# A change to a kernel

A Trainium2 kernel in Tile. Each change is traced through the code before it is run; then its result is given, and at the end why.

## The inputs

From the reference program:

~~~python
D_MODEL = 1024
BATCH = 1
SEQ = 512
DEPTH = 1
GRID_W = 64
CTX_LEN = 256
RMS_EPS = 1e-6
SSD_HEAD_DIM = 64
SSD_WIDTH = D_MODEL
SSD_HEADS = SSD_WIDTH // SSD_HEAD_DIM
SSD_GROUPS = 2
SSD_STATE = 128
SSD_CONV = 3
SSD_CHUNK = 128
SSD_XBC = SSD_WIDTH + 2 * SSD_GROUPS * SSD_STATE
POOL_WINDOWS = (2, 4, 8, 16)
POOL_WIDTH = D_MODEL // 2
POOL_GROUP_DIM = POOL_WIDTH // len(POOL_WINDOWS)
NA_HEAD_DIM = 64
NA_WIDTH = D_MODEL // 2
NA_HEADS = NA_WIDTH // NA_HEAD_DIM
NA_KH = 8
NA_KW = 16
MIX_WIDTH = SSD_WIDTH + POOL_WIDTH + NA_WIDTH
IN_WIDTH = SSD_WIDTH + SSD_XBC + 2 * SSD_HEADS + POOL_WIDTH + 3 * NA_WIDTH
PEER_HEADS = 8
PEER_NKEYS = 128
PEER_EXPERTS = PEER_NKEYS * PEER_NKEYS
PEER_QDIM = 256
PEER_TOPK = 16
PEER_BLOCK = 128
kernel_name = 'hybrid_ssd_pool_natten_peer_dit'
_drawn_inputs = setup_inputs
def setup_inputs(seed: int = 0) -> dict:
    key = jax.random.key(seed)
    ks = jax.random.split(key, 24)
    L, D = DEPTH, D_MODEL
    nrm = lambda k, shape, s: jax.random.normal(k, shape, jnp.float32) * s
    dt0 = jnp.exp(jax.random.uniform(ks[9], (L, 2, SSD_HEADS), jnp.float32, math.log(1e-3), math.log(1e-1)))
    dt_bias = dt0 + jnp.log(-jnp.expm1(-dt0))
    return {
        'x': nrm(ks[0], (BATCH, SEQ, D), 1.0),
        'c': nrm(ks[1], (BATCH, D), 1.0),
        'ctx': nrm(ks[2], (BATCH, CTX_LEN, D), 1.0),
        'c_ctx': nrm(ks[3], (D,), 0.5),
        'ada_w': nrm(ks[4], (L, D, 6 * D), 0.5 * D ** -0.5),
        'ada_b': nrm(ks[5], (L, 6 * D), 0.01),
        'norm1_g': 1.0 + nrm(ks[6], (L, D), 0.01),
        'w_in': nrm(ks[7], (L, D, IN_WIDTH), D ** -0.5),
        'conv_w': nrm(ks[8], (L, SSD_CONV, SSD_XBC), SSD_CONV ** -0.5),
        'conv_b': nrm(ks[10], (L, SSD_XBC), 0.01),
        'a_log': jnp.log(jax.random.uniform(ks[11], (L, 2, SSD_HEADS), jnp.float32, 1.0, 16.0)),
        'dt_bias': dt_bias,
        'd_skip': 1.0 + nrm(ks[12], (L, SSD_HEADS), 0.1),
        'ssd_norm_g': 1.0 + nrm(ks[13], (L, SSD_WIDTH), 0.01),
        'pool_w': nrm(ks[14], (L, len(POOL_WINDOWS), POOL_GROUP_DIM, POOL_GROUP_DIM), POOL_GROUP_DIM ** -0.5),
        'pool_scale': 1.0 + nrm(ks[15], (L, POOL_WIDTH), 0.1),
        'na_rpb': nrm(ks[16], (L, NA_HEADS, 2 * NA_KH - 1, 2 * NA_KW - 1), 0.02),
        'w_out': nrm(ks[17], (L, MIX_WIDTH, D), MIX_WIDTH ** -0.5),
        'norm2_g': 1.0 + nrm(ks[18], (L, D), 0.01),
        'peer_wq': nrm(ks[19], (L, D, PEER_HEADS * PEER_QDIM), D ** -0.5),
        'peer_keys': nrm(ks[20], (L, PEER_HEADS, 2, PEER_NKEYS, PEER_QDIM // 2), (PEER_QDIM // 2) ** -0.5),
        'peer_u': nrm(ks[21], (L, PEER_EXPERTS, D), D ** -0.5),
        'peer_v': nrm(ks[22], (L, PEER_EXPERTS, D), PEER_TOPK ** -0.5),
        'final_g': 1.0 + nrm(ks[23], (D,), 0.01),
    }
def setup_inputs(seed=0):
    import zlib
    import numpy as np
    out = dict(_drawn_inputs(seed))
    spreads = {}
    factors = {'ctx': 3.932,
     'c_ctx': 3.865,
     'ada_b': 5.026,
     'norm1_g': 8.0,
     'conv_b': 64.0,
     'd_skip': 47.216,
     'ssd_norm_g': 64.0,
     'pool_scale': 3.921,
     'na_rpb': 64.0,
     'norm2_g': 64.0,
     'final_g': 34.655}
    for name, (base, spread) in spreads.items():
        noise = np.random.default_rng([zlib.crc32(name.encode()), seed]).standard_normal(out[name].shape)
        drawn = base * np.exp(spread * noise) if base else spread * noise
        out[name] = __import__('jax').numpy.asarray(drawn.astype(out[name].dtype))
    for name, factor in factors.items():
        out[name] = (out[name] * factor).astype(out[name].dtype)
    return out
~~~

## The kernel

This version passes the check below. Parts that the changes do not touch are left out, as marked.

~~~python
import numpy as np
from contextlib import ExitStack
import concourse.bass as bass
import concourse.tile as tile
from concourse import mybir
F32 = mybir.dt.float32
F32R = mybir.dt.float32r
F16 = mybir.dt.float16
I32 = mybir.dt.int32
U32 = mybir.dt.uint32
AF = mybir.ActivationFunctionType
ALU = mybir.AluOpType
AX = mybir.AxisListType
PSUM = bass.MemoryType.PSUM
P = 128
D = 1024
KB = D // P
SEQ = 512
CTX = 256
NTOK = SEQ + CTX
NX = SEQ // P
NT = NTOK // P
NH = 16
HD = 64
XBC0, DT0, PL0, Q0, K0, V0 = 1024, 2560, 2592, 3104, 3616, 4128
EPS = 1e-6
NEG = -3.0e38
MASKED = -1.0e30
TD = 384
TQ = 32
NQ = TD // TQ
GSCALE = 32768.0
WINDOWS = (2, 4, 8, 16)
KCOL = (0, 8, 24, 32)
KVAR = (0, 1, 1, 2)
C_ID, C_U, C_L, C_SU, C_SL, C_ONE, C_SEL = 0, 128, 256, 384, 512, 640, 768
NCST = C_SEL + 4 * 128
# ... lines 38 to 50 left out
def _poolcnt():
    t = np.arange(SEQ)
    out = np.zeros((4, SEQ), np.float32)
    for i, w in enumerate(WINDOWS):
        lo = np.clip(t - w // 2, 0, SEQ - 1)
        hi = np.clip(t + w - w // 2 - 1, 0, SEQ - 1)
        out[i] = 1.0 / (hi - lo + 1)
    return np.ascontiguousarray(np.broadcast_to(out.reshape(1, 4 * SEQ), (P, 4 * SEQ)))
def layout(i):
    f = {k: np.asarray(v) for k, v in i.items()}
    A = {}
# ... lines 62 to 84 left out
    A["rowv"] = np.broadcast_to(rows[None], (P, 80))
    A["rowg"] = np.broadcast_to(np.concatenate([f["norm2_g"][0], f["final_g"]])[None], (P, 2048))
    A["w_in"] = f["w_in"][0]
    wd = np.zeros((D, P), np.float32)
# ... lines 89 to 111 left out
SHAPES = {
    "x": (SEQ, D), "ctx": (CTX, D), "cc": (P, KB * 32), "ada_w": (D, 6 * D), "ada_b": (P, 1536),
    "colv": (P, 76), "rowv": (P, 80), "rowg": (P, 2048), "w_in": (D, 4640), "w_dt": (D, P),
    "w_out": (2048, D), "peer_wq": (D, 2048), "keys": (P, 2048), "pool_w": (P, 512),
    "nabias": (8, 3, P, 256), "peer_ut": (P, P, 8, P), "peer_uv": (P * P, 2 * D),
    "cst": (P, NCST), "pcnt": (P, 4 * SEQ),
}
NAHEAD = 52
AHEAD = [a for a in range(128) if a * NAHEAD % 128 < NAHEAD]
def build(tc, A, out, dbg=None):
    nc = tc.nc
    V, S, G, PE = nc.vector, nc.scalar, nc.gpsimd, nc.tensor
    dbg = dbg or {}
    def dump(name, ap):
        if name in dbg:
            nc.sync.dma_start(dbg[name], ap)
    class Pools:
        def __init__(self):
            self.st = ExitStack()
        def sb(self, name, bufs=1, side="left"):
            with tc.using_default_side(side):
                return self.st.enter_context(tc.tile_pool(name=name, bufs=bufs))
        def ps(self, name, bufs=1, side="left"):
            with tc.using_default_side(side):
                return self.st.enter_context(tc.tile_pool(name=name, bufs=bufs, space=PSUM))
        def close(self):
            self.st.close()
    def split(hi, lo, full, eng=None):
        S.activation(hi, full, AF.Copy)
        (eng or V).tensor_tensor(lo, full, hi.bitcast(F32), ALU.subtract)
    def mm3(ps, ah, al, bh, bl, start, stop):
        PE.matmul(ps, ah, bh, start=start, stop=False)
        PE.matmul(ps, ah, bl, start=False, stop=False)
        PE.matmul(ps, al, bh, start=False, stop=stop)
    def wstream(pools, tag, nraw, nspl, side):
        wr = pools.sb("wraw" + tag, bufs=nraw, side=side)
        ws = pools.sb("wspl" + tag, bufs=nspl, side=side)
        def load(src):
            raw = wr.tile([P, 1024], F32, name="wraw")
            nc.sync.dma_start(raw if len(src.shape) == 2 else raw.rearrange("p (k c) -> p k c", k=src.shape[1]), src)
            return raw
        def spl(raw, nk, eng=None):
            h = ws.tile([P, 1024], F32R, name="wh")
            l = ws.tile([P, 1024], F32R, name="wl")
            split(h, l, raw, eng)
            return h.rearrange("p (k c) -> p k c", k=nk), l.rearrange("p (k c) -> p k c", k=nk)
        return load, spl
    def kpc(src):
        return src.rearrange("(k p) c -> p k c", p=P)
    root = Pools()
    pers = root.sb("pers")
    cc = pers.tile([P, KB, 32], F32, name="cc")
    nc.sync.dma_start(cc, A["cc"].rearrange("p (k c) -> p k c", k=KB))
    cst = pers.tile([P, NCST], F32, name="cst")
    nc.scalar.dma_start(cst, A["cst"])
    ident = cst[:, C_ID:C_ID + P]
    U_in, L_in = cst[:, C_U:C_U + P], cst[:, C_L:C_L + P]
    SU, SL, ONE = cst[:, C_SU:C_SU + P], cst[:, C_SL:C_SL + P], cst[:, C_ONE:C_ONE + P]
    colv = pers.tile([P, 76], F32, name="colv")
    nc.scalar.dma_start(colv, A["colv"])
    rowv = pers.tile([P, 80], F32, name="rowv")
# ... lines 173 to 175 left out
    epsc = pers.tile([P, 1], F32, name="epsc")
    V.memset(epsc, EPS)
    mod = pers.tile([P, 2, 512], F32, name="mod")
    sc1T = pers.tile([P, 2, KB], F32, name="sc1T")
    sh1T = pers.tile([P, 2, KB], F32, name="sh1T")
    sc2T = pers.tile([P, KB], F32, name="sc2T")
    sh2T = pers.tile([P, KB], F32, name="sh2T")
# ... lines 183 to 185 left out
    mix_d = tc.dram_tile([16, P, SEQ], F32, name="mix_d")
    h_d = tc.dram_tile([SEQ, D], F32, name="h_d")
    gd_d = tc.dram_tile([NQ, P, P, TQ], F32, name="gd_d")
    act_d = tc.dram_tile([len(AHEAD), P, TD], F32, name="act_d")
    def rstd_of(pool, ssq, n, width):
        std = pool.tile([P, n], F32, name="std")
        S.activation(std, ssq, AF.Sqrt, bias=epsc, scale=1.0 / width)
        r = pool.tile([P, n], F32, name="rstd")
        V.reciprocal(r, std)
        return r
    nap = Pools()
    na1 = nap.sb("na1")
    kT = na1.tile([P, 4, NTOK], F32, name="kT")
    qT = na1.tile([P, 4, SEQ], F32, name="qT")
    vc = na1.tile([P, 2, 512], F32, name="vc")
    ssdp = Pools()
    si = ssdp.sb("ssdin", side="right")
    xsn = si.tile([P, NT, D], F32, name="xsn")
    Bn = si.tile([P, NT, 256], F32, name="Bn")
    BT = si.tile([P, 2, 770], F32, name="BT")
    CT = si.tile([P, 2, SEQ], F32, name="CT")
    dtn = si.tile([P, 2, NT, NH], F32, name="dtn")
    an = si.tile([P, 2, NT, NH], F32, name="an")
    gp = Pools()
    up = gp.sb("uT", side="right")
    uh = up.tile([P, KB, SEQ], F32R, name="uh")
    ul = up.tile([P, KB, SEQ], F32R, name="ul")
    wload, wspl = wstream(gp, "G", 4, 2, "right")
    psG = gp.ps("psG", bufs=6)
    psT = gp.ps("psT", bufs=2)
    ucp = Pools()
    upc = ucp.sb("uTc")
    uch = upc.tile([P, KB, CTX], F32R, name="uch")
    ucl = upc.tile([P, KB, CTX], F32R, name="ucl")
    ap_ = Pools()
    a1 = ap_.sb("a1")
    def ada_bank(bank, pool):
        adab = pool.tile([P, 512], F32, name="adab")
        nc.scalar.dma_start(adab, A["ada_b"][:, bank * 512:(bank + 1) * 512])
        ps = psG.tile([P, 512], F32, name="acc")
# ... lines 226 to 233 left out
        m = pool.tile([P, 512], F32, name="mod0") if bank == 0 else mod[:, bank - 1, :]
        V.tensor_tensor(m, ps, adab, ALU.add)
        pt = psT.tile([P, 4, P], F32, name="pt")
# ... lines 237 to 239 left out
    def jm(ap):
        return ap.rearrange("p (j m) -> p j m", j=2)
    xin = a1.tile([P, NT, D], F32, name="xin")
    ssq = a1.tile([P, NT], F32, name="ssq")
    for t in range(NT):
        src = A["x"][t * P:(t + 1) * P, :] if t < NX else A["ctx"][(t - NX) * P:(t - NX + 1) * P, :]
        nc.scalar.dma_start(xin[:, t, :], src)
    for t in range(NT):
        junk = a1.tile([P, D], F32, name="junk")
        S.activation(junk, xin[:, t, :], AF.Square, accum_out=ssq[:, t:t + 1])
    rs1 = rstd_of(a1, ssq, NT, D)
    for t in range(NT):
        V.tensor_scalar(xin[:, t, :], xin[:, t, :], rs1[:, t:t + 1], None, ALU.mult)
# ... lines 253 to 256 left out
    for cond, t0, n in ((0, 0, NX), (1, NX, NT - NX)):
        for kb in range(KB):
            pt = psT.tile([P, 4, P], F32, name="pt")
            for j in range(n):
                PE.transpose(pt[:, j, :], xin[:, t0 + j, kb * P:(kb + 1) * P], ident)
            uf = a1.tile([P, 512], F32, name="uf", bufs=2)
# ... lines 263 to 265 left out
            if cond == 0:
                split(uh[:, kb, :], ul[:, kb, :], uf)
            else:
                split(uch[:, kb, :], ucl[:, kb, :], uf[:, :w])
    for nm, ap in (("uh", uh), ("ul", ul), ("uch", uch), ("ucl", ucl)):
        dump(nm, ap.bitcast(F32))
    ap_.close()
    def projT(src, with_ctx=True):
        h, l = wspl(wload(kpc(src)), KB)
        px = psG.tile([P, 512], F32, name="acc")
        pc = psG.tile([P, 512], F32, name="acc") if with_ctx else None
# ... lines 277 to 288 left out
    def projN(c0, nt):
        accs = [psG.tile([P, 512], F32, name="acc") for _ in range(nt)]
        for kk in range(4):
# ... lines 292 to 294 left out
            for t in range(nt):
                for k2 in range(2):
                    k = kk * 2 + k2
                    ah_, al_, tx = (uh, ul, t) if t < NX else (uch, ucl, t - NX)
                    mm3(accs[t], ah_[:, k, tx * P:(tx + 1) * P], al_[:, k, tx * P:(tx + 1) * P],
                        h[:, k2, :], l[:, k2, :], k == 0, k == KB - 1)
        return accs
    cvp = Pools()
    tp = cvp.sb("tmpC", bufs=2, side="right")
    px, pc = projT(A["w_dt"])
    dts = tp.tile([P, NTOK], F32, name="dts", bufs=1)
    S.activation(dts[:, :SEQ], px, AF.Copy)
    S.activation(dts[:, SEQ:], pc[:, :CTX], AF.Copy)
    dtx = tp.tile([P, 2, NT, NH], F32, name="dtx", bufs=1)
    def dir_bc(ap, n):
        return ap.rearrange("p (d h) -> p d h", d=2).unsqueeze(2).broadcast_to([P, 2, n, NH])
    for t0, n in ((0, NX), (NX, NT - NX)):
        pt = psT.tile([P, 4, P], F32, name="pt")
# ... lines 313 to 317 left out
    t1, t2, t3 = (tp.tile([P, 2 * NT * NH], F32, name=nm, bufs=1) for nm in ("sp1", "sp2", "sp3"))
    V.scalar_tensor_tensor(t1, sx, -1.0, sx, ALU.mult, ALU.max)
    S.activation(t1, t1, AF.Exp, scale=-1.0)
# ... lines 321 to 329 left out
    ah = tp.tile([P, 32], F32, name="ah", bufs=1)
# ... lines 331 to 335 left out
    for i in range(2):
        xp = tp.tile([P, 772], F32, name=f"xp{i}", bufs=1)
# ... lines 338 to 340 left out
    for cb in range(12):
# ... lines 342 to 345 left out
        c1 = tp.tile([P, 770], F32, name="c1")
# ... lines 347 to 352 left out
        sT = tp.tile([P, 770], F32, name="sT") if cb < 8 else BT[:, cb - 8, :]
        S.activation(sT, c1, AF.Silu)
        dst = xsn[:, :, cb * P:(cb + 1) * P] if cb < 8 else Bn[:, :, (cb - 8) * P:(cb - 7) * P]
        pt = psT.tile([P, 4, P], F32, name="pt")
        for j in range(4):
            PE.transpose(pt[:, j, :], sT[:, j * P:(j + 1) * P], ident)
        V.tensor_copy(dst[:, 0:4, :], pt)
        pt = psT.tile([P, 4, P], F32, name="pt")
# ... lines 361 to 365 left out
    dump("CT", CT)
    cvp.close()
    for b in range(4):
        px, pc = projT(A["w_in"][:, K0 + b * P:K0 + (b + 1) * P])
        S.activation(kT[:, b, :SEQ], px, AF.Copy)
        S.activation(kT[:, b, SEQ:], pc[:, :CTX], AF.Copy)
    kvp = Pools()
    tv = kvp.sb("tmpV", bufs=2, side="right")
    for t, acc in enumerate(projN(V0, NT)):
        if t < NX:
            vt = tv.tile([P, 512], F32, name="vt")
            V.tensor_copy(vt, acc)
            nc.scalar.dma_start(v_d[t * P:(t + 1) * P, :], vt)
        else:
            V.tensor_copy(vc[:, t - NX, :], acc)
    ucp.close()
    plp = Pools()
    pl1 = plp.sb("pl1")
    pl2 = plp.sb("pl2", bufs=2)
    def ada_rest():
        for r in ada_bank(1, pl1):
            if r is not None:
                V.tensor_copy(jm(sh2T), r[:, 2:4, :, 0])
            yield
        for r in ada_bank(2, pl1):
            if r is not None:
                V.scalar_tensor_tensor(jm(sc2T), r[:, 0:2, :, 0], 1.0, jm(n2g), ALU.add, ALU.mult)
            yield
    ada = ada_rest()
    pend = []
    pw = pl1.tile([P, 4, P], F32, name="pw")
    nc.scalar.dma_start(pw, A["pool_w"].rearrange("p (w t) -> p w t", w=4))
    LP = SEQ + 16
    def pool_out(b, src, dst):
        pp = psG.tile([P, 512], F32, name="acc")
        PE.matmul(pp, pw[:, b, :], src[:, 8:520], start=True, stop=True)
        S.activation(dst[:, 8:520], pp, AF.Copy, scale=pscale[:, b:b + 1])
        nc.scalar.dma_start(mix_d[8 + b], dst[:, 8:520])
    for b in range(4):
        pcnt = pl2.tile([P, SEQ], F32, name="pcnt")
# ... lines 406 to 408 left out
        pl = pl2.tile([P, LP], F32, name="pl")
# ... lines 410 to 412 left out
        a, bb = pl2.tile([P, LP], F32, name="pa"), pl2.tile([P, LP], F32, name="pb")
# ... lines 414 to 422 left out
        if len(pend) > 1:
            pool_out(*pend.pop(0))
    for b in range(4):
        px, _ = projT(A["w_in"][:, Q0 + b * P:Q0 + (b + 1) * P], False)
        next(ada, None)
        if pend and b:
            pool_out(*pend.pop(0))
        V.tensor_scalar(qT[:, b, :].rearrange("p (g r c) -> p r g c", g=4, c=16),
                        px.rearrange("p (r g c) -> p r g c", g=4, c=16), HD ** -0.5, None, ALU.mult)
    for half in range(2):
        for t, acc in enumerate(projN(half * 512, NX)):
            zt = tv.tile([P, 512], F32, name="zt")
# ... lines 435 to 438 left out
    dump("mod", mod)
    plp.close()
    kvp.close()
    gp.close()
    natp = Pools()
    nat = natp.sb("na2", bufs=2)
    mixN = natp.sb("na3").tile([P, 4, SEQ], F32, name="mixN")
    mp = Pools()
    m1 = mp.sb("m1", side="right")
    m2 = mp.sb("m2", bufs=2, side="right")
    psM = mp.ps("psM", bufs=3)
    psT = mp.ps("psT2", bufs=2)
    psY = mp.ps("psY", bufs=1)
    HC = NT * NH
    af = an[:, 0].rearrange("p t h -> p (t h)")
    ab = an[:, 1].rearrange("p t h -> p (t h)")
    def decay(mask, mov, nm):
        ps = psM.tile([P, 512], F32, name="mm")
        PE.matmul(ps[:, :HC], mask, mov, start=True, stop=True)
        d = m1.tile([P, NT, NH], F32, name=nm)
        S.activation(d.rearrange("p t h -> p (t h)"), ps[:, :HC], AF.Exp)
        return d
# ... lines 461 to 465 left out
    def hbc(ap):
        return ap.unsqueeze(2).broadcast_to([P, ap.shape[1], HD])
    def hv(ap):
        return ap.rearrange("p (h q) -> p h q", q=HD)
    def step(prev, c, w, to, nxt):
        xd = m2.tile([P, D], F32, name="xd")
# ... lines 472 to 474 left out
        for g in range(2):
            gs = slice(g * 512, (g + 1) * 512)
            ps = psM.tile([P, 512], F32, name="mm")
            PE.matmul(ps, Bn[:, c, g * P:(g + 1) * P], xd[:, gs], start=True, stop=True)
            if prev is None:
                S.activation(nxt[:, gs], ps, AF.Copy)
            else:
                V.tensor_tensor(nxt[:, gs], nxt[:, gs], ps, ALU.add)
    SB = m1.tile([P, 4, D], F32, name="SB")
    state = {}
    def ssd_ctx():
        sa = m2.tile([P, D], F32, name="sfw")
        step(None, 5, enB, toB, sa)
        step(sa, 4, enB, toB, SB[:, 3, :])
        sf = m2.tile([P, D], F32, name="sfw")
        step(None, 4, enF, toF, sf)
        state["f"] = m2.tile([P, D], F32, name="sfw")
        step(sf, 5, enF, toF, state["f"])
        for c in (3, 2, 1):
            step(SB[:, c, :], c, enB, toB, SB[:, c - 1, :])
    def hb(ap):
        return ap.unsqueeze(2).broadcast_to([P, 4, P])
    def mb(ap):
        return ap.unsqueeze(1).broadcast_to([P, 4, P])
    def ssd_chunk(c):
        sf = state["f"]
        ct = slice(c * P, (c + 1) * P)
        cbU, cbL = [], []
        for g in range(2):
            ps = psM.tile([P, 512], F32, name="mm")
            PE.matmul(ps[:, :P], BT[:, g, ct], CT[:, g, ct], start=True, stop=True)
            u_ = m2.tile([P, P], F32, name=f"cbU{g}")
            l_ = m2.tile([P, P], F32, name=f"cbL{g}")
# ... lines 508 to 511 left out
        y = m2.tile([P, D], F32, name="y")
        G.tensor_tensor(hv(y), hv(xsn[:, c, :]), hbc(rowv[:, 64:80]), ALU.mult)
        zt = m2.tile([P, D], F32, name="ztl", bufs=1)
        nc.sync.dma_start(zt, zs_d[ct, :])
        for g in range(2):
            gs = slice(g * 512, (g + 1) * 512)
            yd = psY.tile([P, 512], F32, name=f"yd{g}")
            for hq in range(2):
                h0 = g * 8 + hq * 4
                hs = slice(h0, h0 + 4)
                mf = m2.tile([P, 4, P], F32, name="mf")
                G.tensor_tensor(mf, mb(U_in), hb(an[:, 0, c, hs]), ALU.mult)
                mbk = m2.tile([P, 4, P], F32, name="mbk")
                G.tensor_tensor(mbk, mb(L_in), hb(an[:, 1, c, hs]), ALU.mult)
                ps = psM.tile([P, 512], F32, name="mm")
                PE.matmul(ps, SU, mf.rearrange("p a b -> p (a b)"), start=True, stop=False)
                PE.matmul(ps, SL, mbk.rearrange("p a b -> p (a b)"), start=False, stop=True)
                ee = m2.tile([P, 4, P], F32, name="ee")
                S.activation(ee.rearrange("p a b -> p (a b)"), ps, AF.Exp)
                t1 = m2.tile([P, 4, P], F32, name="t1")
                t2 = m2.tile([P, 4, P], F32, name="t2")
                G.tensor_tensor(t1, mb(cbU[g]), hb(dtn[:, 0, c, hs]), ALU.mult)
                G.tensor_tensor(t2, mb(cbL[g]), hb(dtn[:, 1, c, hs]), ALU.mult)
                V.tensor_tensor(t1, t1, t2, ALU.add)
                V.tensor_tensor(t1, t1, ee, ALU.mult)
# ... lines 537 to 540 left out
            for st, dec in ((sf, inF), (SB[:, c, :], inB)):
                ps = psM.tile([P, 512], F32, name="mm")
                PE.matmul(ps, CT[:, g, ct], st[:, gs], start=True, stop=True)
                tmp = m2.tile([P, 512], F32, name="ytmp")
# ... lines 545 to 547 left out
        if c < 3:
            state["f"] = m2.tile([P, D], F32, name="sfw")
            step(sf, c, enF, toF, state["f"])
        if "yraw" in dbg:
            nc.sync.dma_start(dbg["yraw"][ct, :], y)
        V.tensor_tensor(y, y, zt, ALU.mult)
        sq = m2.tile([P, 1], F32, name="ysq")
        S.activation(zt, y, AF.Square, accum_out=sq)
        rs = rstd_of(m2, sq, 1, D)
        V.tensor_scalar(y, y, rs, None, ALU.mult)
        for q4 in range(2):
            b4 = slice(q4 * 4, q4 * 4 + 4)
            pt = psT.tile([P, 4, P], F32, name="pt")
            for j in range(4):
                b = q4 * 4 + j
                PE.transpose(pt[:, j, :], y[:, b * P:(b + 1) * P], ident)
            ft = m2.tile([P, 4, P], F32, name="ft")
            V.tensor_tensor(ft, pt, sng[:, b4].unsqueeze(2).broadcast_to([P, 4, P]), ALU.mult)
            nc.scalar.dma_start(mix_d[b4, :, ct].rearrange("b p t -> p b t"), ft)
    def attention(g):
        vl = nat.tile([P, 2, 512], F32, name="vl")
        vsrc = v_d.rearrange("(r c) d -> r c d", c=64)
        for hf in range(2):
            for r in range(4):
                nc.sync.dma_start(vl[r * 32:(r + 1) * 32, hf, :], vsrc[hf * 4 + r, KCOL[g]:KCOL[g] + 32, :])
        for hp in range(4):
            po = psY.tile([P, P], F32, name="po")
            for hh in range(2):
                h = hp * 2 + hh
                hr = slice(64 * hh, 64 * hh + 64)
                nb = nat.tile([P, 256], F32, name="nb", bufs=3)
                nc.sync.dma_start(nb, A["nabias"][h, KVAR[g]])
                sps = psM.tile([P, 512], F32, name="mm")
                lq = qT[hr, hp, g * P:(g + 1) * P]
# ... lines 582 to 585 left out
                pr = nat.tile([P, 512], F32, name="pr", bufs=3)
                mx = nat.tile([P, 4], F32, name="mx", bufs=3)
# ... lines 588 to 590 left out
                sm = nat.tile([P, 4], F32, name="sm", bufs=3)
                S.activation(pr[:, 0:256], pr[:, 0:256], AF.Exp, bias=mx[:, 2:3], accum_out=sm[:, 0:1])
                S.activation(pr[:, 256:512], sps[:, 256:512], AF.Exp, bias=mx[:, 2:3], accum_out=sm[:, 1:2])
                V.tensor_tensor(sm[:, 2:3], sm[:, 0:1], sm[:, 1:2], ALU.add)
                V.reciprocal(sm[:, 3:4], sm[:, 2:3])
                V.tensor_scalar(pr, pr, sm[:, 3:4], None, ALU.mult)
                pt = psT.tile([P, 4, P], F32, name="pt")
                for j in range(4):
                    PE.transpose(pt[:, j, :], pr[:, j * P:(j + 1) * P], ident)
                pT = nat.tile([P, 4, P], F32, name="pT", bufs=3)
                S.activation(pT, pt, AF.Copy)
                for j in range(4):
                    vv = vl[:, j, h * 64:(h + 1) * 64] if j < 2 else vc[:, j - 2, h * 64:(h + 1) * 64]
                    PE.matmul(po[64 * hh:64 * hh + 64, :], vv, pT[:, j, :], start=j == 0, stop=j == 3)
            S.activation(mixN[:, hp, :].rearrange("p (r c) -> p r c", c=64)[:, :, g * 16:(g + 1) * 16],
# ... lines 606 to 611 left out
    for b in range(4):
        nc.scalar.dma_start(mix_d[12 + b], mixN[:, b, :])
    natp.close()
    nap.close()
    wop = Pools()
    wload, wspl = wstream(wop, "O", 4, 3, "left")
    mxp = Pools()
    mxb = mxp.sb("mixB")
    mBh = mxb.tile([P, 8, SEQ], F32R, name="mBh")
    mBl = mxb.tile([P, 8, SEQ], F32R, name="mBl")
# ... lines 622 to 625 left out
    ssd_chunk(3)
    mp.close()
    ssdp.close()
    dump("mBh", mBh.bitcast(F32))
    dump("mBl", mBl.bitcast(F32))
    rp = Pools()
    r1 = rp.sb("r1", side="right")
    u2h = r1.tile([P, KB, SEQ], F32R, name="u2h")
    u2l = r1.tile([P, KB, SEQ], F32R, name="u2l")
    u2G = r1.tile([P, D], F32, name="u2G")
    idxG = r1.tile([P, P], I32, name="idxG")
    gG = r1.tile([P, P], F32, name="gG")
    psUp = rp.ps("psU", bufs=2)
    op = Pools()
    o1 = op.sb("o1", side="right")
    psO = op.ps("psO", bufs=4)
    psT = op.ps("psT3", bufs=2)
    mAh = o1.tile([P, 8, SEQ], F32R, name="mAh")
    mAl = o1.tile([P, 8, SEQ], F32R, name="mAl")
    for t in range(NX):
        ts_ = slice(t * P, (t + 1) * P)
        raw = wload(mix_d[0:8, :, ts_].rearrange("k p t -> p k t"))
        split(mAh[:, :, ts_], mAl[:, :, ts_], raw.rearrange("p (k t) -> p k t", k=8))
    dump("mAh", mAh.bitcast(F32))
    dump("mAl", mAl.bitcast(F32))
    h = o1.tile([P, NX, D], F32, name="h")
    for t in range(NX):
        nc.scalar.dma_start(h[:, t, :], A["x"][t * P:(t + 1) * P, :])
    def row_bc(dst, ps_of, bank, j0):
        for j in range(2):
            ps = ps_of()
            PE.matmul(ps, cst[:, C_SEL + (j0 + j) * P:C_SEL + (j0 + j + 1) * P], mod[:, bank - 1, :],
                      start=True, stop=True)
            S.activation(dst[:, j * 512:(j + 1) * 512], ps, AF.Copy)
    def psu():
        return psUp.tile([P, 512], F32, name="pu")
    g1r = o1.tile([P, D], F32, name="g1r")
    row_bc(g1r, psu, 1, 0)
    for half in range(2):
        hs = slice(half * 512, (half + 1) * 512)
        accs = [psO.tile([P, 512], F32, name="acc") for _ in range(NX)]
        for oi, kk in enumerate((4, 5, 6, 7, 0, 1, 2, 3)):
            hh_, ll_ = wspl(wload(kpc(A["w_out"][kk * 256:(kk + 1) * 256, hs])), 2)
            for t in range(NX):
                for k2 in range(2):
                    k = kk * 2 + k2
                    mh, ml, kx = (mAh, mAl, k) if k < 8 else (mBh, mBl, k - 8)
                    mm3(accs[t], mh[:, kx, t * P:(t + 1) * P], ml[:, kx, t * P:(t + 1) * P],
                        hh_[:, k2, :], ll_[:, k2, :], oi == 0 and k2 == 0, oi == 7 and k2 == 1)
        for t in range(NX):
            tmp = o1.tile([P, 512], F32, name="otmp", bufs=2)
            V.tensor_tensor(tmp, accs[t], g1r[:, hs], ALU.mult)
            G.tensor_tensor(h[:, t, hs], h[:, t, hs], tmp, ALU.add)
    mxp.close()
    wop.close()
    wop = Pools()
    wload, wspl = wstream(wop, "E", 7, 4, "left")
    dump("h", h)
    for t in range(NX):
        nc.scalar.dma_start(h_d[t * P:(t + 1) * P, :], h[:, t, :])
    def u_block(uhh, ull):
        pu = psu()
        for k in range(KB):
            mm3(pu[:, :TD], uhh[:, k, :], ull[:, k, :], u2h[:, k, 0:TD], u2l[:, k, 0:TD], k == 0, k == KB - 1)
        return pu
    def ahead_steps(depth):
        n = len(AHEAD)
        raw, spl = {}, {}
        for i in range(n):
            for m in range(i, n if depth() else i + 1):
                if m not in raw and m <= i + 2 * depth():
                    raw[m] = wload(A["peer_ut"][AHEAD[m]])
                if m not in spl and m <= i + depth():
                    spl[m] = wspl(raw[m], KB, G)
            pu = u_block(*spl.pop(i))
            act = u1.tile([P, TD], F32, name="act0")
            S.activation(act, pu[:, :TD], AF.Gelu)
            nc.scalar.dma_start(act_d[i], act)
            yield
    u_depth = [0]
    ahead = ahead_steps(lambda: u_depth[0])
    o2p = Pools()
    o2 = o2p.sb("o2", side="right")
    ssq = o2.tile([P, NX], F32, name="ssq2")
    junk = o2.tile([P, D], F32, name="junk2")
    for t in range(NX):
        S.activation(junk, h[:, t, :], AF.Square, accum_out=ssq[:, t:t + 1])
    rs2 = rstd_of(o2, ssq, NX, D)
    for t in range(NX):
        V.tensor_scalar(h[:, t, :], h[:, t, :], rs2[:, t:t + 1], None, ALU.mult)
    for kb in range(KB):
        pt = psT.tile([P, 4, P], F32, name="pt")
        for t in range(NX):
            PE.transpose(pt[:, t, :], h[:, t, kb * P:(kb + 1) * P], ident)
        uf = o2.tile([P, 512], F32, name="uf2", bufs=2)
        V.tensor_scalar(uf, pt.rearrange("p a b -> p (a b)"), sc2T[:, kb:kb + 1], sh2T[:, kb:kb + 1], ALU.mult, ALU.add)
        split(u2h[:, kb, :], u2l[:, kb, :], uf)
    n2row = o2.tile([P, D], F32, name="n2row")
    nc.scalar.dma_start(n2row, A["rowg"][:, 0:D])
    bcr = o2.tile([P, D], F32, name="bcr")
    row_bc(bcr, psu, 2, 0)
    G.tensor_tensor(bcr, bcr, n2row, ALU.mult)
    G.tensor_tensor(bcr, bcr, n2row, ALU.add)
    G.tensor_tensor(u2G, h[:, 3, :], bcr, ALU.mult)
    bcr2 = o2.tile([P, D], F32, name="bcr2")
    row_bc(bcr2, psu, 1, 2)
    G.tensor_tensor(u2G, u2G, bcr2, ALU.add)
    dump("u2h", u2h.bitcast(F32))
    dump("u2G", u2G)
    o2p.close()
    op.close()
    tkp = Pools()
    tk = tkp.sb("tk1", side="right")
    tkps = Pools()
    psT = tkps.ps("psT4", bufs=1)
    u1p = Pools()
    u1 = u1p.sb("u1", bufs=3, side="right")
    scp = Pools()
    sc1 = scp.sb("sc1", side="right")
    sc2 = scp.sb("sc2", bufs=2, side="right")
    iota16 = tk.tile([P, 16, P], F16, name="iota16")
    G.iota(iota16, pattern=[[1, 16], [0, P]], base=0, channel_multiplier=0, allow_small_or_imprecise_dtypes=True)
    iotaA = tk.tile([P, P, 8], F16, name="iotaA")
    G.iota(iotaA, pattern=[[1, P], [0, 8]], base=0, channel_multiplier=0, allow_small_or_imprecise_dtypes=True)
    cds = [sc1.tile([P, 136], F32, name=f"cand{i}") for i in range(2)]
    for cd in cds:
        G.memset(cd, NEG)
    vv_ = [sc1.tile([P, 8, 2, 16], F32, name=f"v{t}") for t in range(NX)]
    ix_ = [tk.tile([P, 8, 2, 16], U32, name=f"ix{t}") for t in range(NX)]
    i1T = tk.tile([P, TD], F16, name="i1T")
    i2T = tk.tile([P, TD], F16, name="i2T")
    ghT = tk.tile([P, TD], F16, name="ghT")
    glT = tk.tile([P, TD], F16, name="glT")
    def top16(v, ix, s, n):
        s2 = sc2.tile([P, n], F32, name=f"s{n}")
        V.max(v[:, 0:8], s)
        V.max_index(ix[:, 0:8], v[:, 0:8], s)
        V.match_replace(s2, v[:, 0:8], s, NEG)
        V.max(v[:, 8:16], s2)
        V.max_index(ix[:, 8:16], v[:, 8:16], s2)
    ts_a = [tk.tile([P, 8, 16], F32, name=f"ts{t}") for t in range(NX)]
    pos_a = [tk.tile([P, 8, 16], U32, name=f"pos{t}") for t in range(NX)]
    def scores(hi, pq):
        keys = sc1.tile([P, P], F32, name="keys", bufs=2)
        nc.scalar.dma_start(keys, A["keys"][:, hi * P:(hi + 1) * P])
        qk = sc1.tile([P, 512], F32, name="qk", bufs=2)
        S.activation(qk, pq, AF.Copy)
        ps = psO.tile([P, 512], F32, name="acc")
        for t in range(NX):
            PE.matmul(ps[:, t * P:(t + 1) * P], qk[:, t * P:(t + 1) * P], keys, start=True, stop=True)
        sc = sc1.tile([P, NX, P], F32, name="sc", bufs=3)
        S.activation(sc, ps.rearrange("p (t k) -> p t k", t=NX), AF.Copy)
        if "sc" in dbg:
            nc.sync.dma_start(dbg["sc"][:, :, hi, :], sc)
        hh, i = hi // 2, hi % 2
        for t in range(NX):
# ... lines 782 to 803 left out
    for hi in range(16):
        hh_, ll_ = wspl(wload(kpc(A["peer_wq"][:, hi * P:(hi + 1) * P])), KB, G)
        pq = psO.tile([P, 512], F32, name="acc")
        for k in range(KB):
            mm3(pq, hh_[:, k, :], ll_[:, k, :], u2h[:, k, :], u2l[:, k, :], k == 0, k == KB - 1)
        if pend is not None:
            scores(*pend)
# ... lines 811 to 814 left out
    scores(*pend)
    scp.close()
    order.close()
    order = ExitStack()
    order.enter_context(tc.manual_schedule())
    u_depth[0] = 2
    gdp = Pools()
    tk2 = gdp.sb("tk2", bufs=2, side="right")
    slots = {}
    def route(t):
        ix, ts, pos = ix_[t], ts_a[t], pos_a[t]
        g = tk2.tile([P, 16, 8], F32, name="g")
        e = tk2.tile([P, 8, 16], F32, name="e")
        V.tensor_tensor(e, ts, ts[:, :, 0:1].broadcast_to([P, 8, 16]), ALU.subtract)
        S.activation(e, e, AF.Exp)
        es = tk2.tile([P, 8], F32, name="es")
# ... lines 831 to 834 left out
        pf = tk2.tile([P, 16, 8], F32, name="pf")
        V.tensor_copy(pf, pi)
        a4i = tk2.tile([P, 16, 8], I32, name="a4i")
        V.tensor_scalar(a4i, pi, 4, None, ALU.logical_shift_right)
        a15i = tk2.tile([P, 16, 8], I32, name="a15i")
        V.tensor_scalar(a15i, pi, 15, None, ALU.bitwise_and)
        j1 = tk2.tile([P, 16, 8], F16, name="j1")
        V.scalar_tensor_tensor(j1, pf, -120.0, a4i, ALU.add, ALU.max)
        j2 = tk2.tile([P, 16, 8], F16, name="j2")
# ... lines 844 to 846 left out
        for i, jj in ((0, j1), (1, j2)):
            it = tk2.tile([P, 16, 8], F16, name="it")
            V.tensor_copy(it, ix[:, :, i, :].bitcast(I32).rearrange("p h j -> p j h"))
            eq = tk2.tile([P, 16, P], F16, name="eq", bufs=1)
            V.tensor_tensor(eq, iota16, jj.rearrange("p k h -> p (k h)").unsqueeze(1).broadcast_to([P, 16, P]), ALU.is_equal)
            eqv = eq.rearrange("p j (k h) -> p j k h", h=8)
            V.tensor_tensor(eqv, eqv, it.unsqueeze(2).broadcast_to([P, 16, 16, 8]), ALU.mult)
            for w in (8, 4, 2):
                V.tensor_tensor(eq[:, 0:w, :], eq[:, 0:w, :], eq[:, w:2 * w, :], ALU.add)
            r = tk2.tile([P, P], F32, name=f"ri{i}")
            V.tensor_tensor(r, eq[:, 0, :], eq[:, 1, :], ALU.add)
            res.append(r)
            if i == 0:
                yield
        g = g.rearrange("p k h -> p (k h)")
        if "idx" in dbg:
            for nm, ap in (("i1", res[0]), ("i2", res[1]), ("g", g)):
                nc.sync.dma_start(dbg["idx"][nm][t * P:(t + 1) * P, :], ap)
        slots[t] = (res[0], res[1], g)
        yield
    gs2 = gdp.sb("gd2", bufs=2, side="right")
    psD = gdp.ps("psD", bufs=4)
    def slots_T(t):
        pt = psT.tile([P, 4, P], F32, name="pt")
        for j, s in enumerate(slots[t]):
            PE.transpose(pt[:, j, :], s, ident)
        ts_ = slice(t * P, (t + 1) * P)
        S.activation(i1T[:, ts_], pt[:, 0, :], AF.Copy)
        S.activation(i2T[:, ts_], pt[:, 1, :], AF.Copy)
        S.activation(ghT[:, ts_], pt[:, 2, :], AF.Copy, scale=GSCALE)
        V.scalar_tensor_tensor(glT[:, ts_], pt[:, 2, :], GSCALE, ghT[:, ts_], ALU.mult, ALU.subtract)
    def weights_T(t, nxt):
        for q8 in range(16):
            if q8 % 4 == 0:
                stg = gs2.tile([P, P, TQ], F32, name="stg")
            ts_ = slice(t * P + q8 * 8, t * P + q8 * 8 + 8)
            def tb(ap):
                return ap[:, ts_].unsqueeze(1).broadcast_to([P, P, 8])
            ob = gs2.tile([P, P, 8], F16, name="ob", bufs=3)
            V.tensor_tensor(ob, iotaA, tb(i2T), ALU.is_equal)
            oa = gs2.tile([P, P, 8], F16, name="oa", bufs=1)
            V.tensor_tensor(oa, iotaA, tb(i1T), ALU.is_equal)
            oh = gs2.tile([P, P, 8], F16, name="oh", bufs=3)
            V.tensor_tensor(oh, oa, tb(ghT), ALU.mult)
            ol = gs2.tile([P, P, 8], F16, name="ol", bufs=3)
            V.tensor_tensor(ol, oa, tb(glT), ALU.mult)
            for q4 in range(2):
                ps = psD.tile([P, 4, P], F32, name="gdps")
                for j in range(4):
                    tt = q4 * 4 + j
                    PE.matmul(ps[:, j, :], ob[:, :, tt], oh[:, :, tt], start=True, stop=False)
                    PE.matmul(ps[:, j, :], ob[:, :, tt], ol[:, :, tt], start=False, stop=True)
                t0 = q8 % 4 * 8 + q4 * 4
                S.activation(stg[:, :, t0:t0 + 4].rearrange("p a t -> p t a"), ps, AF.Copy, scale=1.0 / GSCALE)
            if q8 % 4 == 2:
                next(nxt, None)
            if q8 in (1, 2, 4, 6, 7, 9, 10, 12, 14):
                next(ahead, None)
            if q8 == 13 and t < 2:
                slots_T(t + 1)
            if q8 % 4 == 3:
                nc.scalar.dma_start(gd_d[t * 4 + q8 // 4], stg)
    def go_ahead(n):
        for _ in range(n):
            next(ahead, None)
    go_ahead(4)
    for _ in route(0):
        pass
    go_ahead(4)
    slots_T(0)
    for t in range(3):
        nxt = route(t + 1)
        weights_T(t, nxt)
        for _ in nxt:
            pass
        if t == 2:
            V.tensor_copy(gG, slots[3][2])
            V.scalar_tensor_tensor(idxG, slots[3][0], 128.0, slots[3][1], ALU.mult, ALU.add)
    for _ in ahead:
        pass
    order.close()
    gdp.close()
    tkps.close()
    u1p.close()
    tkp.close()
    ep = Pools()
    e1 = ep.sb("e1", side="right")
    esp = Pools()
    ex = esp.sb("ex", bufs=2)
    gl = esp.sb("gl", bufs=6)
    gt = esp.sb("gt", bufs=5, side="right")
    psV = ep.ps("psV", bufs=1)
    accT = [[psV.tile([P, 512], F32, name=f"pv{t}{hf}") for hf in range(2)] for t in range(3)]
    accG = e1.tile([P, D], F32, name="accG")
    G.memset(accG, 0.0)
    actG = e1.tile([P, P], F32, name="actG")
    wG = e1.tile([P, P], F32, name="wG")
    rows, ld, sp, ac, ww, gq, gw = {}, {}, {}, {}, {}, {}, {}
    def e_gather(k):
        rows[k] = gt.tile([P, 2 * D], F32, name="row")
        G.indirect_dma_start(out=rows[k], out_offset=None, in_=A["peer_uv"],
                             in_offset=bass.IndirectOffsetOnAxis(ap=idxG[:, k:k + 1], axis=0))
    def e_dot(k):
        row = rows[k]
        V.tensor_tensor_reduce(row[:, 0:D], row[:, 0:D], u2G, 1.0, 0.0, ALU.mult, ALU.add, actG[:, k:k + 1])
        S.activation(actG[:, k:k + 1], actG[:, k:k + 1], AF.Gelu)
        V.tensor_tensor(wG[:, k:k + 1], actG[:, k:k + 1], gG[:, k:k + 1], ALU.mult)
    def e_acc(k):
        row = rows.pop(k)
        S.activation(row[:, D:2 * D], row[:, D:2 * D], AF.Copy, scale=wG[:, k:k + 1])
        G.tensor_tensor(accG, accG, row[:, D:2 * D], ALU.add)
    def e_load(a):
        if a in AHEAD:
            x = gl.tile([P, TD], F32, name="acl")
            nc.sync.dma_start(x, act_d[AHEAD.index(a)])
        else:
            x = wload(A["peer_ut"][a])
        ld[a] = (x, wload(A["peer_uv"][a * P:(a + 1) * P, D:2 * D]))
    def e_weights(a):
        if a % 4 == 0:
            gq[0] = gl.tile([P, NQ, 4 * TQ], F32, name="gd", bufs=3)
            nc.sync.dma_start(gq[0], gd_d[:, :, a:a + 4, :].rearrange("q b a t -> b q (a t)"))
        gd = gq[0][:, :, a % 4 * TQ:(a % 4 + 1) * TQ]
        gw[a] = gd
    def e_split_u(a):
        if a not in AHEAD:
            sp[a, 0] = wspl(ld[a][0], KB)
    def e_split_v(a):
        sp[a, 1] = wspl(ld[a][1], 2)
    def e_u(a):
        if a in AHEAD:
            ac[a] = ld[a][0]
            return
        pu = u_block(*sp.pop((a, 0)))
        ac[a] = ex.tile([P, TD], F32, name="act")
        S.activation(ac[a], pu[:, :TD], AF.Gelu)
    def e_w(a):
        x = ac.pop(a)
        xq = x.rearrange("p (q t) -> p q t", q=NQ)
        V.tensor_tensor(xq, xq, gw.pop(a), ALU.mult)
        wh = ex.tile([P, TD], F32R, name="wwh")
        wl = ex.tile([P, TD], F32R, name="wwl")
        split(wh, wl, x)
        ww[a] = (wh, wl)
    def e_v(a):
        wh, wl = ww.pop(a)
        vh, vl = sp.pop((a, 1))
        for t in range(3):
            for hf in range(2):
                mm3(accT[t][hf], wh[:, t * P:(t + 1) * P], wl[:, t * P:(t + 1) * P], vh[:, hf, :], vl[:, hf, :],
                    a == 0, a == P - 1)
    def within(f, i):
        if 0 <= i < P:
            f(i)
    with tc.manual_schedule():
        for i in range(-4, P + 1):
            within(e_load, i + 4)
            within(e_gather, i + 4)
            within(e_weights, i + 2)
            within(e_dot, i)
            within(e_split_u, i + 2)
            within(e_split_v, i + 1)
            within(e_u, i + 1)
            within(e_w, i + 1)
            within(e_acc, i)
            within(e_v, i)
    esp.close()
    wop.close()
    fp = Pools()
    f1 = fp.sb("f1")
    g2r = f1.tile([P, D], F32, name="g2r")
    row_bc(g2r, psu, 2, 2)
    fgr = f1.tile([P, D], F32, name="fgr")
    nc.scalar.dma_start(fgr, A["rowg"][:, D:2 * D])
    hx = f1.tile([P, NX, D], F32, name="hx")
    for t in range(NX):
        nc.sync.dma_start(hx[:, t, :], h_d[t * P:(t + 1) * P, :])
    fsq = f1.tile([P, NX], F32, name="fsq")
    for t in range(NX):
        ft = f1.tile([P, D], F32, name="ft", bufs=2)
        for hf in range(2):
            hs = slice(hf * 512, (hf + 1) * 512)
            src = accT[t][hf] if t < 3 else accG[:, hs]
            if "peer" in dbg:
                V.tensor_copy(ft[:, hs], src)
                nc.sync.dma_start(dbg["peer"][t * P:(t + 1) * P, hs], ft[:, hs])
            V.tensor_tensor(ft[:, hs], src, g2r[:, hs], ALU.mult)
        V.tensor_tensor(ft, ft, hx[:, t, :], ALU.add)
        sqj = f1.tile([P, D], F32, name="sqj")
        S.activation(sqj, ft, AF.Square, accum_out=fsq[:, t:t + 1])
        r = rstd_of(f1, fsq[:, t:t + 1], 1, D)
        V.scalar_tensor_tensor(ft, ft, r, fgr, ALU.mult, ALU.mult)
        nc.sync.dma_start(out[t * P:(t + 1) * P, :], ft)
    fp.close()
    ep.close()
    rp.close()
    root.close()
def kernel(**inputs):
    import concourse.bacc as _bacc
    from concourse.bass_utils import run_bass_kernel_spmd as _run
    arrays = layout(inputs)
    nc = _bacc.Bacc("TRN2", target_bir_lowering=False, num_devices=1)
    A = {n: nc.dram_tensor("in_" + n, SHAPES[n], F32, kind="ExternalInput").ap() for n in SHAPES}
    out = nc.dram_tensor("out_0", (SEQ, D), F32, kind="ExternalOutput").ap()
    with tile.TileContext(nc) as tc:
        build(tc, A, out)
    r = _run(nc, [{"in_" + n: arrays[n] for n in SHAPES}], core_ids=[0])
    return r.results[0]["out_0"].reshape(1, SEQ, D)
~~~

## The check

Each version is built for the chip and then run in the instruction-level simulator with its race detector on. The run must end, and the outputs must be finite and agree with the reference within bounds. A version can fail by a data race, a semaphore race, a deadlock, NaN or inf, wrong values, a read of memory that it has not written, or a refusal by the build. The simulator fills memory that was never written with NaN and refuses most reads of bytes that still belong to an earlier tile. Tile gives a tile its slot at its first write; tiles of one tag take their slots in the order in which the code first writes them, while other ready work may be reordered; a deadlock over slots is found when the kernel is built.

## Change 1, to the kernel above

~~~diff
--- before.py
+++ after.py
@@ -934,9 +934,13 @@
     esp = Pools()
     ex = esp.sb("ex", bufs=2)
     gl = esp.sb("gl", bufs=6)
-    gt = esp.sb("gt", bufs=5, side="right")
+    gt = esp.sb("gt", bufs=4, side="right")
     psV = ep.ps("psV", bufs=1)
     accT = [[psV.tile([P, 512], F32, name=f"pv{t}{hf}") for hf in range(2)] for t in range(3)]
+    g2r = e1.tile([P, D], F32, name="g2r")
+    fgr = e1.tile([P, D], F32, name="fgr")
+    hx = e1.tile([P, NX, D], F32, name="hx")
+    fsq = e1.tile([P, 2 * NX], F32, name="fsq")
     accG = e1.tile([P, D], F32, name="accG")
     G.memset(accG, 0.0)
     actG = e1.tile([P, P], F32, name="actG")
@@ -964,7 +968,7 @@
         ld[a] = (x, wload(A["peer_uv"][a * P:(a + 1) * P, D:2 * D]))
     def e_weights(a):
         if a % 4 == 0:
-            gq[0] = gl.tile([P, NQ, 4 * TQ], F32, name="gd", bufs=3)
+            gq[0] = gl.tile([P, NQ, 4 * TQ], F32, name="gd", bufs=2)
             nc.sync.dma_start(gq[0], gd_d[:, :, a:a + 4, :].rearrange("q b a t -> b q (a t)"))
         gd = gq[0][:, :, a % 4 * TQ:(a % 4 + 1) * TQ]
         gw[a] = gd
@@ -984,24 +988,47 @@
         x = ac.pop(a)
         xq = x.rearrange("p (q t) -> p q t", q=NQ)
         V.tensor_tensor(xq, xq, gw.pop(a), ALU.mult)
-        wh = ex.tile([P, TD], F32R, name="wwh")
-        wl = ex.tile([P, TD], F32R, name="wwl")
+        wh = ex.tile([P, TD], F32R, name="wwh", bufs=3)
+        wl = ex.tile([P, TD], F32R, name="wwl", bufs=3)
         split(wh, wl, x)
         ww[a] = (wh, wl)
-    def e_v(a):
-        wh, wl = ww.pop(a)
-        vh, vl = sp.pop((a, 1))
-        for t in range(3):
-            for hf in range(2):
-                mm3(accT[t][hf], wh[:, t * P:(t + 1) * P], wl[:, t * P:(t + 1) * P], vh[:, hf, :], vl[:, hf, :],
-                    a == 0, a == P - 1)
+    def e_v(a, t):
+        wh, wl = ww[a]
+        vh, vl = sp[a, 1]
+        for hf in range(2):
+            mm3(accT[t][hf], wh[:, t * P:(t + 1) * P], wl[:, t * P:(t + 1) * P], vh[:, hf, :], vl[:, hf, :],
+                a == 0, a == P - 1)
+    def f_load():
+        nc.sync.dma_start(fgr, A["rowg"][:, D:2 * D])
+        for t in (3, 0, 1, 2):
+            nc.sync.dma_start(hx[:, t, :], h_d[t * P:(t + 1) * P, :])
+        row_bc(g2r, psu, 2, 2)
+    def final(t):
+        ft = hx[:, t, :]
+        sqj = fx.tile([P, D], F32, name="sqj")
+        for hf in range(2):
+            hs = slice(hf * 512, (hf + 1) * 512)
+            src = accT[t][hf] if t < 3 else accG[:, hs]
+            if "peer" in dbg:
+                V.tensor_copy(sqj[:, hs], src)
+                nc.sync.dma_start(dbg["peer"][t * P:(t + 1) * P, hs], sqj[:, hs])
+            V.tensor_tensor(sqj[:, hs], src, g2r[:, hs], ALU.mult)
+            V.tensor_tensor(ft[:, hs], sqj[:, hs], ft[:, hs], ALU.add)
+            S.activation(sqj[:, hs], ft[:, hs], AF.Square, accum_out=fsq[:, 2 * t + hf:2 * t + hf + 1])
+        V.tensor_tensor(fsq[:, 2 * t:2 * t + 1], fsq[:, 2 * t:2 * t + 1], fsq[:, 2 * t + 1:2 * t + 2], ALU.add)
+        r = rstd_of(fx, fsq[:, 2 * t:2 * t + 1], 1, D)
+        for hf in range(2):
+            hs = slice(hf * 512, (hf + 1) * 512)
+            V.scalar_tensor_tensor(ft[:, hs], ft[:, hs], r, fgr[:, hs], ALU.mult, ALU.mult)
+            nc.sync.dma_start(out[t * P:(t + 1) * P, hs], ft[:, hs])
     def within(f, i):
         if 0 <= i < P:
             f(i)
+    LAST = 3
     with tc.manual_schedule():
         for i in range(-4, P + 1):
             within(e_load, i + 4)
-            within(e_gather, i + 4)
+            within(e_gather, i + 3)
             within(e_weights, i + 2)
             within(e_dot, i)
             within(e_split_u, i + 2)
@@ -1009,36 +1036,21 @@
             within(e_u, i + 1)
             within(e_w, i + 1)
             within(e_acc, i)
-            within(e_v, i)
+            if 0 <= i < P - LAST:
+                for t in range(3):
+                    e_v(i, t)
+                del ww[i], sp[i, 1]
+            if i == 100:
+                f_load()
+        fx = esp.sb("fx", bufs=1)
+        final(3)
+        for t in range(3):
+            for a in range(P - LAST, P):
+                e_v(a, t)
+            final(t)
     esp.close()
+    ep.close()
     wop.close()
-    fp = Pools()
-    f1 = fp.sb("f1")
-    g2r = f1.tile([P, D], F32, name="g2r")
-    row_bc(g2r, psu, 2, 2)
-    fgr = f1.tile([P, D], F32, name="fgr")
-    nc.scalar.dma_start(fgr, A["rowg"][:, D:2 * D])
-    hx = f1.tile([P, NX, D], F32, name="hx")
-    for t in range(NX):
-        nc.sync.dma_start(hx[:, t, :], h_d[t * P:(t + 1) * P, :])
-    fsq = f1.tile([P, NX], F32, name="fsq")
-    for t in range(NX):
-        ft = f1.tile([P, D], F32, name="ft", bufs=2)
-        for hf in range(2):
-            hs = slice(hf * 512, (hf + 1) * 512)
-            src = accT[t][hf] if t < 3 else accG[:, hs]
-            if "peer" in dbg:
-                V.tensor_copy(ft[:, hs], src)
-                nc.sync.dma_start(dbg["peer"][t * P:(t + 1) * P, hs], ft[:, hs])
-            V.tensor_tensor(ft[:, hs], src, g2r[:, hs], ALU.mult)
-        V.tensor_tensor(ft, ft, hx[:, t, :], ALU.add)
-        sqj = f1.tile([P, D], F32, name="sqj")
-        S.activation(sqj, ft, AF.Square, accum_out=fsq[:, t:t + 1])
-        r = rstd_of(f1, fsq[:, t:t + 1], 1, D)
-        V.scalar_tensor_tensor(ft, ft, r, fgr, ALU.mult, ALU.mult)
-        nc.sync.dma_start(out[t * P:(t + 1) * P, :], ft)
-    fp.close()
-    ep.close()
     rp.close()
     root.close()
 def kernel(**inputs):
~~~

### Trace

1. The diff in order.
 - `gt` goes from 5 to 4 bufs (tag `row`, 8192 B each).
 - `e1` (right side) gains `g2r`, `fgr`, `hx`, `fsq`.
 - `gd` goes from 3 to 2 bufs; `wwh` and `wwl` go from 2 to 3.
 - `e_v(a)` becomes `e_v(a, t)` and no longer pops `ww` and `sp`.
 - `f_load` and `final(t)` are new; `e_gather` moves to `i + 3`.
 - The loop runs `e_v` only for `i < 125`, and `f_load` at i=100.
 - `fx` opens on the left, then come `final(3)` and, per t, three `e_v` and `final(t)`.
 - The old tail pool `fp` goes, and `ep.close()` now precedes `wop.close()`.

2. Gathers. Is a row slot wanted while still held? At trip i the order is `e_gather(i + 3)`, `e_dot(i)`, `e_acc(i)`. The first trip that gathers is i=-3 (row 0); at i=0 row 3 takes the fourth slot. At i=1 row 4 needs row 0's slot, whose last readers are the ACT scale and GpSimd add in `e_acc(0)`, written at i=0. At i=124 row 127 needs row 123, finished at i=123. Every release precedes its taker.

3. `gd`. `e_weights(i + 2)` writes a tile when a%4==0. Group 0 comes at i=-2, group 4 at i=2, group 8 at i=6. Group 8 needs group 0's slot, last read by `e_w(3)` at i=2. At i=6 `e_w(7)` still reads group 4, which sits in the other slot. The last, group 124 at i=122, replaces group 116, last read by `e_w(119)` at i=118. Two slots are enough.

4. `wwh`/`wwl` with the deferral. Tiles 125, 126 and 127 stay live until the final loops. `e_w(127)` at i=126 needs tile 124's slot, and `e_v(124, t)` ran at i=124 since 124 < 125. Three held, three slots, and nothing asks for a fourth.

5. Split pool: tags `wh` and `wl` have 4 slots each (`wstream(wop, "E", 7, 4, "left")`), shared by u and v splits. Does holding v125, v126 and v127 starve a split? Membership in AHEAD: 124*52 mod 128 = 48, inside; 125 gives 100, outside; 126 gives 24, inside; 127 gives 76, outside. First writes near the end:
 - i=123: u125, v124
 - i=124: v125
 - i=125: u127, v126
 - i=126: v127

 With u125 in slot 0, v124 takes 1, v125 takes 2, u127 takes 3, v126 takes 0 (u125 was read by `e_u(125)` at i=124) and v127 takes 1 (v124 was read by `e_v(124)` at i=124). `e_u(127)` follows v127 and reads u127, still in slot 3. Exactly four live tiles, with no cycle.

6. Raw slots: `wload` still has 7, and v raws are released by `e_split_v`, whose place is unchanged. `acl` tiles are last read in `e_w`, also unchanged. The deferral adds no hold there.

7. Accumulation. Each `accT[t][hf]` has its own 2 KiB bank. `start` is true at a==0 on the first of three matmuls only, and `stop` at a==127. Bank t gets 0..124 in the loop, then 125, 126, 127 before `final(t)`; no other start reaches the bank. The Trainium skill's PSUM page says a first_mm clears bits of its own bank only, so `row_bc` in the psU banks does not disturb the sums. Banks: 2 for psU plus 6 for psV is 8.

8. Does VectorE reading `accT[0]` collide with TensorE on t=1? They touch different banks, and within bank 0 the read follows a=127 by the tracked dependency. `final(3)` reads only SBUF `accG`, complete after `e_acc(127)` at i=127.

9. Dictionary lifetimes. `del ww[i], sp[i, 1]` removes 0..124; `e_v(a, t)` reads 125..127 without popping, three times each. `sp[a, 0]` is still popped by `e_u`. No missing key.

10. New reads and their writers. `fgr`, all four `hx` slices and `g2r` are written by `f_load` at i=100. `h_d` was stored before the normalisation of `h`, as the old tail used it, through a tracked DRAM tile. `row_bc` reads `cst` and `mod` in `pers`, open until `root.close()`. Its two `pu` tiles take slots whose earlier readers are Gelus already issued. `fx` is assigned before `final` is called.

11. `final` arithmetic. Columns 2t and 2t+1 of `fsq` cover 0..7 in a tile of width 8. Both are written by `accum_out` before being added, giving the full 1024-wide sum for `rstd_of(..., 1, D)`. Each half of `sqj` is fully written by the multiply before the add reads it, and Square overwrites it afterwards. The add goes elementwise in place into `hx`, at identical addresses. The final scale writes each half, then the DMA stores exactly those columns; eight stores cover 512 by 1024. VectorE takes at most one PSUM input, and all starts are partition 0.

12. Slots in `fx`: `sqj`, `std` and `rstd` have one each. The next `final` first writes them after the prior one's readers in written order. Those readers wait on nothing later, so there is no deadlock.

13. Space, bytes per partition, at the new peak.
 - `wop`: 7*4096 + 8*4096 = 61440.
 - `ex`: act 3072, wwh 4608, wwl 4608 = 12288.
 - `gl`: acl 9216, gd 2*6144 = 12288; total 21504.
 - `fx`: 4096 + 64 = 4160.
 - `r1`: 16384*2 + 4096 + 512*2 = 37888.
 - `e1`: g2r 4096, fgr 4096, hx 16384, fsq 32, accG 4096, actG and wG 1024 = 29728.
 - `gt`: 32768.
 - `pers`, printed tiles: 1024 + 5120 + 320 + 320 + 32 + 4096 + 192 = 11104.

 The sum is 210880. The Trainium skill's SBUF page gives about 208 KiB usable, leaving about 2,000. Lines 173 to 175 and 183 to 185 are left out and could add to `pers`. The printed uses `sng`, `n2g` and `pscale` are per-partition columns that would take little. The margin is thin but positive.

14. Pool order. Left: wop, ex, gl, fx; right: r1, e1, gt; PSUM: psU, psV. `esp.close()` unwinds fx, gt, gl, ex, then `ep` leaves e1 and psV, then `wop`. Each is top of its own side when closed. Opening `fx` inside the manual schedule has nothing waiting on it earlier.

15. Weighing. No step gave a fault. The riskiest new access is the deferred read of `sp[a, 1]` and `ww[a]` for 125..127, closed by `if 0 <= i < P - LAST` with `bufs=3` and the four split slots counted in step 5. The remaining doubt is the margin of about 2,000 bytes. The forecast is a pass.

Verdict before the run: it passes the check (chance of passing: 86 in 100).

### Result

The version passed the check.

## Why change 1 passed

A near version deadlocked:

~~~text
DeadlockException: Deadlock detected!
Tile row_9809 (needed by I-9812, InstDMACopy from kernel.py::951) is waiting for a slot of tag 'row' (without tag= or offset=, a tile's tag is its name) of pool 'gt' (bufs=4); all of that tag's slots are held by row_9762, row_9770, row_9778, row_9788.
Tile wraw_10102 (needed by I-10103, InstDMACopy from kernel.py::151) is waiting for a slot of tag 'wraw' (without tag= or offset=, a tile's tag is its name) of pool 'wrawE' (bufs=7); all of that tag's slots are held by wraw_10058, wraw_10100, wraw_9878, wraw_9943, wraw_9945, wraw_9989, wraw_9991.
[cut]
~~~

From that version to this one:

~~~diff
--- before.py
+++ after.py
@@ -1029,5 +1029,5 @@
         for i in range(-4, P + 1):
             within(e_load, i + 4)
-            within(e_gather, i + 4)
+            within(e_gather, i + 3)
             within(e_weights, i + 2)
             within(e_dot, i)
~~~

The place most easily broken is the row pool, cut to `bufs=4`. Under `tc.manual_schedule()`, with gathers at `i + 3`, trip 0 gathers row 3 into the fourth slot and then runs `e_dot(0)` and `e_acc(0)`. Row 4 is first written at trip 1, after row 0's last readers. `within(e_gather, i + 3)` keeps this right.

The near version had `i + 4` with four slots. At trip 0 it had to write row 4 before `e_acc(0)`, whose `G.tensor_tensor` stands behind that gather on the same Pool queue. Row 0 could never be released. The message shows this: `row_9809` waits for tag `row`, and four earlier rows hold all four slots. The `wraw` entry is likely downstream, because later vector work needs the missing row; the cut message does not prove it.

The rule comes from the message and the code: within an engine's fixed order, a tile's first write needs a slot that does not wait for a later instruction on the same engine to free it.

The other tags hold by the same count. `gd` needs two tiles. `wwh` and `wwl` keep 125 to 127 in three slots. The split tags peak at four live tiles. The deferred matmuls end each bank before its `final(t)`.

On a chip. No chip run of this version is shown, and a pass in the simulator leaves that open.

The trace in hindsight. The forecast was right. Step 2 decided it: it counted row 3 at trip 0 and row 4 at trip 1, the exact distance the near version lacks. Recounted: 124 and 126 are in `AHEAD` and 125 and 127 are not; step 13's sum is 210880 bytes, about 2,000 below about 212,800. That step rested on left-out lines that might add to `pers`, with a guess that `sng`, `n2g` and `pscale` take little; the pass settles that the build found room. Step 15 called the deferred `sp` and `ww` reads the riskiest, while the near run shows the row distance was at least as fragile; its closure in step 2 stands.

To carry over. When a change cuts a pool's `bufs` inside `tc.manual_schedule()`, count the tiles written before the oldest one's last reader in written order, and check that the prefetch distance fits the slots that are left.
